# A change to a kernel

A Trainium2 kernel in Tile. Each change is traced through the code before it is run; then its result is given, and at the end why.

## The inputs

From the reference program:

~~~python
D_MODEL = 1024
BATCH = 1
SEQ = 512
DEPTH = 2
D_FF = 2816
N_HEADS = 16
N_KV_GROUPS = 2
HEADS_PER_GROUP = N_HEADS // N_KV_GROUPS
HEAD_DIM = 64
CMP_LEN = 32
CMP_STRIDE = 16
CMP_HIDDEN = 256
SEL_LEN = 64
N_SELECT = 16
WINDOW = 512
Q_BLOCK = 128
POOL_WINDOWS = (2, 4, 8, 16)
POOL_GROUP_DIM = 128
POOL_WIDTH = len(POOL_WINDOWS) * POOL_GROUP_DIM
N_BRANCHES = 2
Q_WIDTH = N_HEADS * HEAD_DIM
KV_WIDTH = N_KV_GROUPS * HEAD_DIM
N_NSA_GATES = 3 * N_HEADS
IN_SPLITS = (Q_WIDTH, KV_WIDTH, KV_WIDTH, KV_WIDTH, KV_WIDTH, KV_WIDTH, KV_WIDTH,
             N_NSA_GATES, POOL_WIDTH, N_BRANCHES * D_MODEL)
IN_WIDTH = sum(IN_SPLITS)
RMS_EPS = 1e-6
ALIBI_MAX_BIAS = 8.0
kernel_name = "hybrid_pool_nsa_macaron_gated"
_drawn_inputs = setup_inputs
def setup_inputs(seed: int = 0) -> dict:
    key = jax.random.key(seed)
    ks = jax.random.split(key, 24)
    def dense(k, shape, fan_in):
        return jax.random.normal(k, shape, jnp.float32) * (fan_in ** -0.5)
    def gain(k, shape):
        return 1.0 + 0.01 * jax.random.normal(k, shape, jnp.float32)
    L = DEPTH
    return {
        "x": jax.random.normal(ks[0], (BATCH, SEQ, D_MODEL), jnp.float32),
        "ffn1_norm": gain(ks[1], (L, D_MODEL)),
        "ffn1_w_gate": dense(ks[2], (L, D_MODEL, D_FF), D_MODEL),
        "ffn1_w_up": dense(ks[3], (L, D_MODEL, D_FF), D_MODEL),
        "ffn1_w_down": dense(ks[4], (L, D_FF, D_MODEL), D_FF),
        "mix_norm": gain(ks[5], (L, D_MODEL)),
        "w_in": dense(ks[6], (L, D_MODEL, IN_WIDTH), D_MODEL),
        "cmp_pos": 0.1 * jax.random.normal(ks[7], (L, CMP_LEN, HEAD_DIM), jnp.float32),
        "cmp_k_w1": dense(ks[8], (L, CMP_LEN * HEAD_DIM, CMP_HIDDEN), CMP_LEN * HEAD_DIM),
        "cmp_k_w2": dense(ks[9], (L, CMP_HIDDEN, HEAD_DIM), CMP_HIDDEN),
        "cmp_v_w1": dense(ks[10], (L, CMP_LEN * HEAD_DIM, CMP_HIDDEN), CMP_LEN * HEAD_DIM),
        "cmp_v_w2": dense(ks[11], (L, CMP_HIDDEN, HEAD_DIM), CMP_HIDDEN),
        "pool_w": dense(ks[12], (L, len(POOL_WINDOWS), POOL_GROUP_DIM, POOL_GROUP_DIM), POOL_GROUP_DIM),
        "pool_scale": 1.0 + 0.1 * jax.random.normal(ks[13], (L, POOL_WIDTH), jnp.float32),
        "w_branch_pool": dense(ks[14], (L, POOL_WIDTH, D_MODEL), POOL_WIDTH),
        "w_branch_nsa": dense(ks[15], (L, Q_WIDTH, D_MODEL), Q_WIDTH),
        "w_out": dense(ks[16], (L, D_MODEL, D_MODEL), D_MODEL),
        "ffn2_norm": gain(ks[17], (L, D_MODEL)),
        "ffn2_w_gate": dense(ks[18], (L, D_MODEL, D_FF), D_MODEL),
        "ffn2_w_up": dense(ks[19], (L, D_MODEL, D_FF), D_MODEL),
        "ffn2_w_down": dense(ks[20], (L, D_FF, D_MODEL), D_FF),
        "final_norm": gain(ks[21], (D_MODEL,)),
    }
def setup_inputs(seed=0):
    import zlib
    import numpy as np
    out = dict(_drawn_inputs(seed))
    spreads = {}
    factors = {'ffn1_norm': 8.0,
     'mix_norm': 7.584,
     'cmp_pos': 2.876,
     'ffn2_norm': 8.0,
     'final_norm': 5.479}
    for name, (base, spread) in spreads.items():
        noise = np.random.default_rng([zlib.crc32(name.encode()), seed]).standard_normal(out[name].shape)
        drawn = base * np.exp(spread * noise) if base else spread * noise
        out[name] = __import__('jax').numpy.asarray(drawn.astype(out[name].dtype))
    for name, factor in factors.items():
        out[name] = (out[name] * factor).astype(out[name].dtype)
    return out
~~~

## The kernel

This version passes the check below.

~~~python
from contextlib import ExitStack
import numpy as np
import concourse.bacc as _bacc
import concourse.bass as bass
import concourse.tile as tile
from concourse import mybir
from concourse.bass_utils import run_bass_kernel_spmd
from concourse.masks import make_identity
F32 = mybir.dt.float32
F32R = mybir.dt.float32r
AF = mybir.ActivationFunctionType
ALU = mybir.AluOpType
AX = mybir.AxisListType
P = 128
T = 512
TB = T // P
D = 1024
ND = D // P
DEPTH = 2
NFF = 2816 // P
H = 16
G = 2
DH = 64
NCMP = 31
EPS = 1e-6
MASKED = 1e30
OFF_KC, OFF_KS, OFF_KW, OFF_GATE = 1024, 1280, 1536, 1792
OFF_POOL, OFF_GP, OFF_GA = 1840, 2352, 3376
SLOPES = [float(np.float32(2.0 ** (-(h + 1) / 2))) for h in range(H)]
BANKS = {"mm": 2, "sc": 2, "pt": 3, "pv": 1}
FF_CHUNKS = ((0, 8), (8, 8), (16, 6))
ROWS = {"ffn1_norm": 0, "mix_norm": 16, "ffn2_norm": 32, "final_norm": 48,
        "pool_scale": 56, "cmp_pos": 64}
N_ROWS = 96
def f32(ap):
    return ap.bitcast(F32)
def bc(ap, axis, n):
    return ap.unsqueeze(axis).broadcast_to(
        list(ap.shape[:axis]) + [n] + list(ap.shape[axis:])
    )
class Trunk:
    def __init__(self, ctx, tc, io):
        self.tc, self.nc, self.io = tc, tc.nc, io
        self.dx = {}
        self.sb = ctx.enter_context(tc.tile_pool(name="sb", bufs=1))
        self.ps = ctx.enter_context(
            tc.tile_pool(name="ps", bufs=2, space=bass.MemoryType.PSUM)
        )
        self.dr = ctx.enter_context(
            tc.tile_pool(name="dr", bufs=1, space=bass.MemoryType.DRAM)
        )
    def unit(self, tag, bufs, dt=F32, name=None, shape=(P, T)):
        return self.sb.tile(list(shape), dt, tag=tag, bufs=bufs, name=name or tag)
    def whole(self, shape, name, bufs=1):
        n = int(np.prod(shape[1:]))
        t = self.unit(name, bufs, F32, name, (P, -(-n // 64) * 64))[:, :n]
        return t if len(shape) == 2 else t.rearrange("p (a b) -> p a b", a=shape[1])
    def s(self, name="s"):
        return self.unit("s", 5, F32, name)
    def pr(self, name="pr"):
        return self.unit("pr", 5, F32R, name)
    def big(self, dt, name):
        return self.unit("A", 3, dt, name, (P, 8, T))
    def sm(self, w, name="sm"):
        return self.unit("sm", 12, F32, name, (P, w))
    def bank(self, tag):
        return self.ps.tile([P, T], F32, tag=tag, bufs=BANKS[tag], name="ps_" + tag)
    def load(self, src, kt, cols):
        raw = self.unit("wr", 3, F32, "wr", (P, 2048))
        v = raw[:, : kt * cols].rearrange("p (k c) -> p k c", k=kt)
        self.nc.sync.dma_start(v, src.rearrange("(k p) c -> p k c", p=P))
        return v
    def wsplit(self, v):
        a, b = v.shape[1], v.shape[2]
        out = []
        for nm in ("wh", "wl"):
            t = self.unit("w", 6, F32R, nm, (P, 1024))
            out.append(t[:, : a * b].rearrange("p (a b) -> p a b", a=a))
        hi, lo = out
        self.split(hi, lo, v)
        return hi, lo
    def split(self, hi, lo, src):
        self.nc.scalar.activation(hi, src, AF.Copy)
        self.nc.vector.tensor_sub(lo, src, f32(hi))
    def mm3(self, out, terms, first=True, last=True):
        n = len(terms)
        for i, (lh, ll, rh, rl) in enumerate(terms):
            self.nc.tensor.matmul(out, lh, rh, start=first and i == 0, stop=False)
            self.nc.tensor.matmul(out, lh, rl, start=False, stop=False)
            self.nc.tensor.matmul(out, ll, rh, start=False,
                                  stop=last and i == n - 1)
    def proj(self, tag, w, act):
        out = self.bank(tag)
        hi, lo = w
        self.mm3(
            out,
            [(hi[:, k], lo[:, k], act[k][0], act[k][1]) for k in range(hi.shape[1])],
        )
        return out
    def constants(self):
        nc, io = self.nc, self.io
        const = self.whole
        self.ident = const((P, P), "ident")
        make_identity(nc, self.ident)
        self.ones = const((P, P), "ones")
        nc.vector.memset(self.ones, 1.0)
        small = const((P, 64), "small")
        self.mhalf, self.qcol, self.block = (small[:, a:b] for a, b in ((0, 4), (4, 12), (12, 14)))
        nc.vector.memset(self.mhalf, -0.5)
        self.cols = const((P, N_ROWS), "cols")
    def load_columns(self, names):
        nc, io = self.nc, self.io
        rows = self.s("rows")[:, :P]
        r0 = min(ROWS[nm] for nm in names)
        n = 0
        for nm in names:
            src = io[nm]
            if nm == "cmp_pos":
                src = src.rearrange("l (a b) c -> (l a) (b c)", b=2)
            elif nm == "final_norm":
                src = src.rearrange("(k c) -> k c", c=P)
            else:
                src = src.rearrange("l (k c) -> (l k) c", c=P)
            r = ROWS[nm] - r0
            n = max(n, r + src.shape[0])
            nc.scalar.dma_start(rows[r : r + src.shape[0]], src)
        pt = self.bank("pv")
        nc.tensor.transpose(pt[:, :n], rows[:n], self.ident[:n, :n])
        nc.vector.tensor_copy(self.cols[:, r0 : r0 + n], pt[:, :n])
    def constants2(self):
        nc = self.nc
        const = self.whole
        self.dist = const((P, T), "dist")
        nc.gpsimd.iota(self.dist, pattern=[[-1, T]], base=384, channel_multiplier=1,
                       allow_small_or_imprecise_dtypes=True)
        nc.gpsimd.affine_select(out=self.dist, in_=self.dist, pattern=[[-1, T]],
                                compare_op=ALU.is_ge, fill=MASKED, base=384,
                                channel_multiplier=1)
        self.distc = const((P, T), "distc")
        for j in range(4):
            sl = self.distc[32 * j : 32 * j + 32]
            nc.gpsimd.iota(sl, pattern=[[1, T]], base=-31, channel_multiplier=-16,
                           allow_small_or_imprecise_dtypes=True)
            nc.gpsimd.affine_select(out=sl, in_=sl, pattern=[[1, T]],
                                    compare_op=ALU.is_ge, fill=MASKED, base=-31,
                                    channel_multiplier=-16)
        for h in range(H):
            e = h % 2
            nc.gpsimd.memset(self.qcol[e * DH : e * DH + DH, h // 2 : h // 2 + 1],
                             -(DH ** -0.5) / SLOPES[h])
        nc.gpsimd.memset(self.block, 0.0)
        for j in range(4):
            nc.gpsimd.memset(self.block[32 * j : 32 * j + 32, j % 2 : j % 2 + 1], 1.0)
        self.ramp = const((P, 4, 16), "ramp")
        for g in range(4):
            for t in range(2 << g):
                nc.gpsimd.memset(self.ramp[:, g, t : t + 1],
                                 float(np.float32((2 << g) / (t + 1))))
    def gain(self, x, col):
        g = self.cols[:, col : col + 1]
        hi = self.unit("xg", 16, F32R, "xh")
        lo = self.unit("xg", 16, F32R, "xl")
        self.gained = (
            self.nc.scalar.activation(hi, x, AF.Copy, scale=g),
            self.nc.vector.scalar_tensor_tensor(lo, x, g, f32(hi), ALU.mult, ALU.subtract),
        )
        return hi, lo
    def norm_piece(self, d, x, row, split=True):
        nc = self.nc
        if d == 0:
            self.xnext = []
        if split:
            self.xnext.append(self.gain(x, row + d))
        if d == 0:
            self.acc = self.s("acc")
            nc.scalar.activation(self.acc, x, AF.Square)
        else:
            sq = self.s("sq")
            nc.scalar.activation(sq, x, AF.Square)
            nc.vector.tensor_add(self.acc, self.acc, sq)
        if d == ND - 1:
            self.xg, self.inv = self.xnext, None
    def stats(self):
        nc = self.nc
        st = self.bank("pv")
        for tb in range(TB):
            nc.tensor.matmul(st[:, 2 * tb : 2 * tb + 2], self.acc[:, tb * P : tb * P + P],
                             self.ones[:, :2], start=True, stop=True)
        self.inv_rms(st[:, : 2 * TB : 2])
        R = self.inv_rms_rows() if self.xg else None
        self.inv = (self.inv[0], R)
    @property
    def R(self):
        if self.inv is None:
            self.stats()
        return self.inv[1]
    @property
    def rcol(self):
        if self.inv is None:
            self.stats()
        return self.inv[0]
    def inv_rms(self, sums):
        v = self.sm(TB, "v")
        self.nc.vector.tensor_scalar(v, sums, 1.0 / D, EPS, ALU.mult, ALU.add)
        rcol = self.whole((P, TB), "rcol", 2)
        self.nc.gpsimd.tensor_tensor(rcol, v, self.mhalf, op=ALU.pow)
        self.inv = (rcol, None)
    def inv_rms_rows(self):
        nc = self.nc
        dg = self.s("dg").rearrange("p (b c) -> p b c", b=TB)
        nc.vector.tensor_mul(dg, bc(self.ident, 1, TB), bc(self.rcol, 2, P))
        rp = self.bank("pv")
        nc.tensor.matmul(rp, self.ones, dg.rearrange("p b c -> p (b c)"), start=True, stop=True)
        R = self.unit("R", 1, F32, "R")
        nc.vector.tensor_copy(R, rp)
        return R
    def run_steps(self, steps, nxt=0):
        fetches = [i for i, (f, _) in enumerate(steps) if f]
        for i, (_, run) in enumerate(steps):
            while nxt < len(fetches) and (nxt == 0 or fetches[nxt - 1] <= i):
                steps[fetches[nxt]][0]()
                nxt += 1
            run()
    def units(self, src, n, kt, cols, cut, use, rows=False, pre=None):
        steps = []
        per = (kt if rows else cols) // cut
        for b in range(n):
            box = {}
            for u in range(per):
                def fetch(b=b, u=u, box=box):
                    if u == 0:
                        box["raw"] = self.load(src(b), kt, cols)
                    raw, sl = box["raw"], slice(u * cut, u * cut + cut)
                    box[u] = self.wsplit(raw[:, sl] if rows else raw[:, :, sl])
                    if pre:
                        pre(b * per + u)
                def run(b=b, u=u, box=box):
                    use(b * per + u, box.pop(u))
                steps.append((fetch, run))
        return steps
    def ffn(self, wg, wu, wd, on_x):
        nc = self.nc
        steps = []
        for ci, (f0, nf) in enumerate(FF_CHUNKS):
            last = ci == len(FF_CHUNKS) - 1
            st = {"act": []}
            def cols(w, f0=f0):
                return lambda b: w[:, f0 * P + b * 256 : f0 * P + b * 256 + 256]
            def gate(i, w, st=st):
                g = self.proj("sc", w, self.xg)
                z = st[i] = self.s("z")
                nc.vector.tensor_mul(z, g, self.R)
                nc.scalar.activation(z, z, AF.Silu)
            def up(i, w, st=st):
                up = self.proj("pt", w, self.xg)
                if i % 4 == 0:
                    st["t"] = self.big(F32R, "act")
                z, u = st.pop(i), self.s("u")
                nc.vector.tensor_mul(u, up, self.R)
                nc.vector.tensor_mul(u, u, z)
                hi, lo = st["t"][:, i % 4], st["t"][:, 4 + i % 4]
                self.split(hi, lo, u)
                st["act"].append((hi, lo))
            def down(d, w, st=st, last=last):
                o = self.proj("mm", w, st["act"])
                x = self.x[d]
                nc.vector.scalar_tensor_tensor(x, o, 0.5, x, ALU.mult, ALU.add)
                if last:
                    on_x(d, x)
            g = self.units(cols(wg), nf // 2, 8, 256, P, gate)
            u = self.units(cols(wu), nf // 2, 8, 256, P, up)
            for i in range(0, nf, 2):
                steps += g[i : i + 2] + u[i : i + 2]
            steps += self.units(
                lambda b, f0=f0, nf=nf: wd[f0 * P : (f0 + nf) * P, b * 256 : b * 256 + 256],
                4, nf, 256, P, down)
        return steps
    def key_cmp_in(self, j, w):
        p = self.proj("mm", w, self.xg)
        xt = self.unit("pc", 2, F32, "Xc").rearrange("p (g t) -> p g t", g=G)
        for g in range(G):
            for par in range(2):
                rows = slice(g * DH, g * DH + DH)
                self.nc.vector.tensor_mul(xt[par * DH : par * DH + DH, g],
                                          p[rows, par::2], self.R[rows, par::2])
        self.Xc[j] = xt
    def keys(self, br, w):
        nc = self.nc
        p = self.proj("mm", w, self.xg)
        kk = self.s("kk")
        nc.vector.tensor_mul(kk, p, self.R)
        for g in range(G):
            same = slice(g * DH, g * DH + DH)
            other = slice(DH - g * DH, 2 * DH - g * DH)
            src, hi, lo = kk[same], self.KH[g], self.KL[g]
            nc.scalar.activation(hi[same, br], src, AF.Copy)
            nc.vector.tensor_sub(lo[same, br], src, f32(hi[same, br]))
            nc.scalar.activation(hi[other, br], src, AF.Copy)
            nc.vector.tensor_sub(lo[other, br], src, f32(hi[same, br]))
    def values(self, tb):
        nc = self.nc
        p = self.bank("mm")
        blk = slice(tb * P, tb * P + P)
        self.mm3(p[:, :304], [(xh[:, blk], xl[:, blk], self.wvh[:, k, :304],
                               self.wvl[:, k, :304]) for k, (xh, xl) in enumerate(self.xg)])
        pv = p[:, :256].rearrange("p (a c) -> p a c", a=4)
        r = self.rcol[:, tb : tb + 1]
        nc.scalar.activation(self.V[:, tb, :, 0], pv, AF.Copy, scale=r)
        nc.vector.scalar_tensor_tensor(self.V[:, tb, :, 1], pv, r,
                                       f32(self.V[:, tb, :, 0]), ALU.mult, ALU.subtract)
        nc.scalar.activation(self.gates[:, tb], p[:, 256:304], AF.Sigmoid, scale=r)
    def key_value_steps(self, l):
        nc = self.nc
        w_in = self.io["w_in"][l]
        self.Xc = [None, None]
        box = {}
        def fetch_kv(br):
            off = (OFF_KS, OFF_KW)[br]
            if br == 0:
                self.wvh, self.wvl = self.big(F32R, "wvh"), self.big(F32R, "wvl")
            raw = self.load(w_in[:, off : off + 256], 8, 256)
            box[br] = self.wsplit(raw[:, :, :P])
            c = slice(br * P, br * P + P)
            self.split(self.wvh[:, :, c], self.wvl[:, :, c], raw[:, :, P:])
            if br == 1:
                gr = self.s("gr")[:, : 8 * 48].rearrange("p (k c) -> p k c", k=8)
                nc.sync.dma_start(
                    gr, w_in[:, OFF_GATE : OFF_GATE + 48].rearrange("(k p) c -> p k c", p=P))
                self.split(self.wvh[:, :, 256:304], self.wvl[:, :, 256:304], gr)
        def run_kv(br):
            if br == 0:
                self.KH = [self.unit("K", 4, F32R, "KH", (P, 2, T)) for _ in range(G)]
                self.KL = [self.unit("K", 4, F32R, "KL", (P, 2, T)) for _ in range(G)]
            self.keys(br, box.pop(br))
        def run_v(tb):
            if tb == 0:
                self.V = self.unit("V", 1, F32R, "V", (P, TB, 4, 2, DH))
                self.gates = self.unit("gates", 1, F32, "gates", (P, TB, 48))
            self.values(tb)
        steps = self.units(lambda b: w_in[:, OFF_KC : OFF_KC + 256], 1, 8, 256, P, self.key_cmp_in)
        steps += [(lambda br=br: fetch_kv(br), lambda br=br: run_kv(br)) for br in range(2)]
        steps += [(None, lambda tb=tb: run_v(tb)) for tb in range(TB)]
        return steps
    def compress_steps(self, l, which):
        nc, io = self.nc, self.io
        w1 = io[("cmp_k_w1", "cmp_v_w1")[which]][l]
        w2 = io[("cmp_k_w2", "cmp_v_w2")[which]][l]
        pos = self.cols[:, ROWS["cmp_pos"] + 16 * l : ROWS["cmp_pos"] + 16 * l + 16]
        st = {}
        def blocks(i):
            X = self.Xc[which]
            bl = self.s("bl")[:, :256].rearrange("p (k m) -> p k m", k=4)
            nc.vector.memset(bl[:, :, 62:], 0.0)
            b4 = bl[:, :, :62].rearrange("p k (g n) -> p k g n", g=G)
            for g in range(G):
                src = bass.AP(tensor=X.tensor, offset=X[:, g, 4 * i : 4 * i + 1].offset,
                              ap=[list(X.ap[0]), [1, 4], [8, NCMP]])
                nc.vector.tensor_add(b4[:, :, g], src, bc(pos[:, 4 * i : 4 * i + 4], 2, NCMP))
            hl = self.pr("blk").rearrange("p (k r m) -> p k r m", k=4, r=2)
            self.split(hl[:, :, 0], hl[:, :, 1], bl)
            st[i] = hl.rearrange("p k r m -> p k (r m)")
        def use(i, w):
            if i == 0:
                st["hid"] = self.bank("sc")
            bl = st.pop(i)
            for k in range(4):
                for part in range(2):
                    nc.tensor.matmul(st["hid"][:, :256], bl[:, k], w[part][:, k],
                                     start=i + k + part == 0, stop=i == 3 and k == 3 and part == 1)
        steps = self.units(lambda b: w1[b * 1024 : b * 1024 + 1024], 2, 8, 256, 4, use, rows=True,
                           pre=blocks)
        steps.append((None, lambda: self.compress_out(w2, st["hid"], which)))
        return steps
    def compress_out(self, w2, hid, which):
        nc = self.nc
        hs = self.s("hs")[:62, :256]
        nc.scalar.activation(hs, hid[64:126, :256], AF.Copy)
        nc.vector.tensor_add(hs, hid[:62, :256], hs)
        nc.scalar.activation(hs, hs, AF.Gelu_apprx_tanh)
        tp = self.bank("pt")
        for c in range(2):
            nc.tensor.transpose(tp[:, c * 62 : c * 62 + 62], hs[:, c * P : c * P + P],
                                self.ident[:62, :62])
        w2r = self.s("w2r")[:, :128].rearrange("p (c d) -> p c d", c=2)
        nc.sync.dma_start(w2r, w2.rearrange("(c p) d -> p c d", p=P))
        w2h, w2l = self.pr("w2h"), self.pr("w2l")
        if which == 0:
            hh, hl = self.pr("hh")[:, :124], self.pr("hl")[:, :124]
            self.split(hh, hl, tp[:, :124])
            w2h, w2l = (w[:, :256].rearrange("p (c r d) -> p c r d", c=2, r=2)
                        for w in (w2h, w2l))
            self.split(w2h, w2l, bc(w2r, 2, 2))
            kp = self.bank("pv")
            self.mm3(kp[:, :62], [
                (w2h[:, c].rearrange("p r d -> p (r d)"), w2l[:, c].rearrange("p r d -> p (r d)"),
                 hh[:, c * 62 : c * 62 + 62], hl[:, c * 62 : c * 62 + 62]) for c in range(2)])
            self.Kc = []
            for g in range(G):
                kc = self.unit("Kc", 2, F32R, "Kc", (P, 2, 224))
                nc.gpsimd.memset(f32(kc), 0.0)
                self.split(kc[:, 0, 96:127], kc[:, 1, 96:127], kp[:, g * NCMP : g * NCMP + NCMP])
                self.Kc.append(kc)
            return
        hh, hl = (self.pr(n).rearrange("p (a j n) -> p a j n", a=4, j=4) for n in ("hh", "hl"))
        nc.gpsimd.memset(f32(hh), 0.0)
        nc.gpsimd.memset(f32(hl), 0.0)
        src = bc(tp[:, :124].rearrange("p (a n) -> p a n", a=4), 2, 4)
        for a in range(4):
            self.split(hh[:, a, :, :NCMP], hl[:, a, :, :NCMP], src[:, a])
        w2h, w2l = (w[:, :128].rearrange("p (c d) -> p c d", c=2) for w in (w2h, w2l))
        self.split(w2h, w2l, w2r)
        self.Vc = []
        for g in range(G):
            vp = self.bank("pv")
            self.mm3(vp[:, :DH], [
                (hh[:, 2 * c + g].rearrange("p j n -> p (j n)"),
                 hl[:, 2 * c + g].rearrange("p j n -> p (j n)"), w2h[:, c], w2l[:, c])
                for c in range(2)])
            vm = self.s("vm")[:, :128].rearrange("p (j d) -> p j d", j=2)
            nc.vector.tensor_mul(vm, bc(vp[:, :DH], 1, 2), bc(self.block, 2, DH))
            vc = self.unit("Vc", 2, F32R, "Vc", (P, 2, 2, DH))
            self.split(vc[:, :, 0], vc[:, :, 1], vm)
            self.Vc.append(vc)
    def pool_weights(self, l):
        nc = self.nc
        pw = self.s("pw").rearrange("p (g c) -> p g c", g=4)
        nc.sync.dma_start(pw, self.io["pool_w"][l].rearrange("g c d -> c g d"))
        self.pwh, self.pwl = (self.wvh[:, i : i + 4, 384:] for i in (0, 4))
        self.split(self.pwh, self.pwl, pw)
        self.mixed = self.big(F32R, "mixed")
    def pool_unit(self, l, g, w):
        nc = self.nc
        if g == 0:
            self.pool_weights(l)
        p = self.proj("mm", w, self.xg)
        u = self.s("u")
        nc.vector.tensor_mul(u, p, self.R)
        a = u
        for st in range(g + 1):
            sh = 1 << st
            b = self.s("win")
            nc.vector.tensor_copy(b[:, :sh], a[:, :sh])
            nc.vector.tensor_add(b[:, sh:], a[:, sh:], a[:, : T - sh])
            a = b
        n = 2 << g
        nc.vector.tensor_mul(a[:, :n], a[:, :n], self.ramp[:, g, :n])
        nc.vector.scalar_tensor_tensor(a, a, 1.0 / n, u, ALU.mult, ALU.subtract)
        dh, dl = self.pr("dh"), self.pr("dl")
        self.split(dh, dl, a)
        self.delta[g] = (dh, dl)
    def pool_mix(self, l, g):
        nc = self.nc
        dh, dl = self.delta.pop(g)
        p = self.bank("mm")
        self.mm3(p, [(self.pwh[:, g], self.pwl[:, g], dh, dl)])
        sc = self.cols[:, ROWS["pool_scale"] + 4 * l + g : ROWS["pool_scale"] + 4 * l + g + 1]
        hi, lo = self.mixed[:, g], self.mixed[:, 4 + g]
        nc.scalar.activation(hi, p, AF.Copy, scale=sc)
        nc.vector.scalar_tensor_tensor(lo, p, sc, f32(hi), ALU.mult, ALU.subtract)
    def query_unit(self, m, w):
        nc = self.nc
        p = self.proj("mm", w, self.xg)
        qn = self.s("qn")
        nc.vector.scalar_tensor_tensor(qn, p, self.qcol[:, m : m + 1], self.R, ALU.mult, ALU.mult)
        for e in range(2):
            q = self.unit("x", 8, F32R, "q")
            me, other = slice(e * DH, e * DH + DH), slice(DH - e * DH, 2 * DH - e * DH)
            nc.scalar.activation(q[me], qn[me], AF.Copy)
            nc.vector.tensor_sub(q[other], qn[me], f32(q[me]))
            self.qs[2 * m + e] = q
    def cmp_probs(self, qd):
        nc = self.nc
        kc = self.Kc[qd // 2]
        sp = self.bank("sc")
        for j in range(4):
            for part in range(2):
                nc.tensor.matmul(sp, kc[:, part, 96 - 32 * j : 224 - 32 * j], self.qs[4 * qd + j],
                                 start=j + part == 0, stop=j == 3 and part == 1)
        st = self.s("st")
        nc.vector.tensor_add(st, sp, self.distc)
        tp = self.bank("pt")
        for qb in range(TB):
            nc.tensor.transpose(tp[:, qb * P : qb * P + P], st[:, qb * P : qb * P + P], self.ident)
        t3 = tp.rearrange("p (a n) -> p a n", n=32)
        m = self.sm(16, "mc")
        nc.vector.tensor_reduce(m, t3, axis=AX.X, op=ALU.min)
        nc.vector.tensor_scalar(m, m, 1e20, None, ALU.min)
        e = self.s("ec")
        e3 = e.rearrange("p (a n) -> p a n", n=32)
        nc.vector.tensor_sub(e3, t3, bc(m, 2, 32))
        for j in range(4):
            ej = e3[:, j::4]
            nc.scalar.activation(ej, ej, AF.Exp, scale=-SLOPES[4 * qd + j])
        c = self.sm(16, "cc")
        nc.vector.tensor_reduce(c, e3, axis=AX.X, op=ALU.add)
        nc.vector.tensor_scalar(c, c, 1e-30, None, ALU.max)
        nc.vector.reciprocal(c, c)
        c3 = c.rearrange("p (b j) -> p b j", j=4)
        nc.vector.tensor_mul(c3, c3, self.gates[:, :, 12 * qd : 12 * qd + 12 : 3])
        nc.gpsimd.tensor_mul(e3, e3, bc(c, 2, 32))
        tp = self.bank("pt")
        for qb in range(TB):
            nc.tensor.transpose(tp[:, qb * P : qb * P + P], e[:, qb * P : qb * P + P], self.ident)
        self.pc[qd] = []
        for e in range(2):
            pc = self.unit("pc", 2, F32R, "pc")
            me, other = slice(e * DH, e * DH + DH), slice(DH - e * DH, 2 * DH - e * DH)
            nc.scalar.activation(pc[me], tp[me], AF.Copy)
            nc.vector.tensor_sub(pc[other], tp[me], f32(pc[me]))
            self.pc[qd].append(pc)
    def head_probs(self, h):
        nc = self.nc
        g, q = h // 8, self.qs.pop(h)
        m, c = self.sm(8, "m"), self.sm(8, "c")
        probs = self.probs[h] = {}
        def slot():
            i = self.tpos % 16
            self.tpos += 1
            return self.tbuf[i // 8][:, i % 8]
        def softmax_num(t, sp, i, nk):
            nc.vector.tensor_tensor_reduce(t, sp, self.dist[:, T - nk :], SLOPES[h], 3e38,
                                           ALU.add, ALU.min, m[:, i : i + 1])
            nc.scalar.activation(t, t, AF.Exp, scale=-1.0, bias=m[:, i : i + 1],
                                 accum_out=c[:, i : i + 1])
        for qb in range(TB):
            nk = P * (qb + 1)
            qq = q[:, qb * P : qb * P + P]
            if qb < 2:
                sp = self.bank("sc")[:, : 2 * nk]
                for i, K in enumerate((self.KH[g], self.KL[g])):
                    nc.tensor.matmul(sp, qq, K[:, :, :nk], start=i == 0, stop=i == 1)
                t2 = slot()[:, : 2 * nk].rearrange("p (r k) -> p r k", r=2)
                s2 = sp.rearrange("p (r k) -> p r k", r=2)
                for br in range(2):
                    softmax_num(t2[:, br], s2[:, br], 2 * qb + br, nk)
                    probs[qb, br] = t2[:, br]
            else:
                for br in range(2):
                    sp = self.bank("sc")[:, :nk]
                    for i, K in enumerate((self.KH[g], self.KL[g])):
                        nc.tensor.matmul(sp, qq, K[:, br, :nk], start=i == 0, stop=i == 1)
                    t = slot()[:, :nk]
                    softmax_num(t, sp, 2 * qb + br, nk)
                    probs[qb, br] = t
            ci = c[:, 2 * qb : 2 * qb + 2]
            nc.vector.reciprocal(ci, ci)
            nc.vector.tensor_mul(ci, ci, self.gates[:, qb, 3 * h + 1 : 3 * h + 3])
            for br in range(2):
                t = probs[qb, br]
                nc.vector.tensor_scalar(t, t, ci[:, br : br + 1], None, ALU.mult)
    def head_out(self, h):
        nc = self.nc
        g, probs = h // 8, self.probs.pop(h)
        ops = []
        for br in range(2):
            for kbs in ((0,), (1,), (2, 3)):
                tp = self.bank("pt")
                w, place = 0, []
                for kb in kbs:
                    place.append((kb, w))
                    for qb in range(kb, TB):
                        nc.tensor.transpose(tp[:, w : w + P],
                                            probs[qb, br][:, kb * P : kb * P + P], self.ident)
                        w += P
                ph, pl = self.pr("ph"), self.pr("pl")
                self.split(ph[:, :w], pl[:, :w], tp[:, :w])
                for kb, w0 in place:
                    n = T - kb * P
                    for pp in (ph, pl):
                        ops.append((self.V[:, kb, 2 * br + g].rearrange("p a d -> p (a d)"),
                                    pp[:, w0 : w0 + n], n))
        ops.append((self.Vc[g][:, h % 2].rearrange("p a d -> p (a d)"),
                    self.pc[h // 4][h % 4 // 2], T))
        out = self.bank("pv")
        for i, (lhsT, rhs, n) in enumerate(ops):
            nc.tensor.matmul(out[:, T - n :], lhsT, rhs, start=i == 0, stop=i == len(ops) - 1)
        tmp = self.s("otmp")
        nc.scalar.activation(tmp[:DH], out[DH:], AF.Copy)
        r = (h % 2) * DH
        nc.vector.tensor_add(self.o[r : r + DH, h // 2], out[:DH], tmp[:DH])
    def mixer(self, l, on_x):
        nc, io = self.nc, self.io
        w_in = io["w_in"][l]
        def scratch(name):
            return self.dr.tile([ND, P, T], F32, tag=f"{name}{l}", name=f"{name}{l}")
        dx, dP, dB, dA = (scratch(n) for n in ("dx", "dP", "dB", "dA"))
        self.dx[l] = dx
        self.qs, self.pc, self.probs, self.delta = {}, {}, {}, {}
        def win(off):
            return lambda b: w_in[:, off + b * 256 : off + b * 256 + 256]
        def gate_to(dst):
            def use(d, w):
                p = self.proj("mm", w, self.xg)
                z = self.s("z")
                nc.vector.tensor_mul(z, p, self.R)
                nc.sync.dma_start(dst[d], z)
            return use
        def branch_pool(i, w):
            mixed = [(self.mixed[:, g], self.mixed[:, 4 + g]) for g in range(4)]
            for j in range(2):
                c = slice(j * P, j * P + P)
                p = self.proj("mm", (w[0][:, :, c], w[1][:, :, c]), mixed)
                z = self.s("bp")
                nc.scalar.activation(z, p, AF.Copy)
                nc.sync.dma_start(dB[2 * i + j], z)
        def pairs(off, use):
            return self.units(win(off), 4, 8, 256, P, use)
        q = pairs(0, self.query_unit)
        gp, ga = pairs(OFF_GP, gate_to(dP)), pairs(OFF_GA, gate_to(dA))
        u = self.units(win(OFF_POOL), 2, 8, 256, P, lambda g, w: self.pool_unit(l, g, w))
        bp = self.units(lambda b: io["w_branch_pool"][l][:, b * T : b * T + T], 2, 4, T, 256,
                        branch_pool)
        steps = self.key_value_steps(l)
        ck, cv = self.compress_steps(l, 0), self.compress_steps(l, 1)
        mix = [(None, lambda g=g: self.pool_mix(l, g)) for g in range(4)]
        steps += [ck[0], u[0], ck[1], u[1], ck[2], mix[0], u[2], ck[3], mix[1], u[3], cv[0],
                  mix[2], q[0], cv[1], ck[4], mix[3], q[1], cv[2], bp[0], cv[3], bp[1], cv[4],
                  bp[2]]
        def start():
            self.tbuf, self.tpos = [self.big(F32, "tbuf") for _ in range(2)], 0
            self.o = self.big(F32, "o")
        steps += [bp[3], (None, start)]
        fill = [gp[0:1] + q[2:3], gp[1:2] + q[3:4], gp[2:3], gp[3:4],
                gp[4:5] + q[4:5], gp[5:6] + q[5:6], gp[6:7], gp[7:8],
                ga[0:1] + q[6:7], ga[1:2] + q[7:8], ga[2:3], ga[3:4],
                ga[4:5], ga[5:6], ga[6:7], ga[7:8]]
        for h in range(H):
            if h % 4 == 0:
                steps.append((None, lambda h=h: self.cmp_probs(h // 4)))
            steps.append((None, lambda h=h: self.head_probs(h)))
            if h:
                steps.append((None, lambda h=h: self.head_out(h - 1)))
            steps += fill[h]
        steps.append((None, lambda: self.head_out(H - 1)))
        oh, merged, streams, nx = [], [], {}, [None] * ND
        box = {}
        def split_out():
            for k in range(ND):
                hi, lo = self.unit("xg", 16, F32R, "oh"), self.unit("xg", 16, F32R, "ol")
                self.split(hi, lo, self.o[:, k])
                oh.append((hi, lo))
            box["mh"], box["ml"] = self.big(F32R, "mh"), self.big(F32R, "ml")
        steps.append((None, split_out))
        def pre_nsa(d):
            tiles = [self.s(n) for n in ("sA", "sP", "bP")]
            for t, src in zip(tiles, (dA, dP, dB)):
                nc.sync.dma_start(t, src[d])
            for t in tiles[:2]:
                nc.scalar.activation(t, t, AF.Sigmoid)
            nc.gpsimd.tensor_mul(tiles[2], tiles[2], tiles[1])
            streams[d] = tiles
        def branch_nsa(d, w):
            p = self.proj("mm", w, oh)
            sA, _, mP = streams.pop(d)
            nc.vector.tensor_mul(sA, p, sA)
            nc.vector.tensor_add(sA, sA, mP)
            hi, lo = box["mh"][:, d], box["ml"][:, d]
            self.split(hi, lo, sA)
            merged.append((hi, lo))
        def pre_out(d):
            nx[d] = self.unit("x", 8, F32, "x")
            nc.sync.dma_start(nx[d], dx[d])
        def out(d, w):
            p = self.proj("mm", w, merged)
            nc.vector.tensor_add(nx[d], p, nx[d])
            on_x(d, nx[d])
            if d == ND - 1:
                self.x = nx
        def cols(name):
            return lambda b: io[name][l][:, b * 256 : b * 256 + 256]
        steps += self.units(cols("w_branch_nsa"), 4, 8, 256, P, branch_nsa, pre=pre_nsa)
        steps += self.units(cols("w_out"), 4, 8, 256, P, out, pre=pre_out)
        return steps
    def run(self):
        nc, io = self.nc, self.io
        xin = self.big(F32, "xin").rearrange("p k t -> p (k t)").rearrange(
            "p (b c) -> p b c", b=TB)
        self.constants()
        self.load_columns(["ffn1_norm"])
        steps = self.steps()
        for i in range(4):
            nc.sync.dma_start(
                xin[:, :, i * 256 : i * 256 + 256],
                io["x"][0, :, i * 256 : i * 256 + 256].rearrange("(b p) c -> p b c", p=P),
            )
            if i == 1:
                steps[0][0]()
        self.x, self.xg = [], []
        tps = []
        for d in range(ND):
            tp = self.bank(("mm", "sc", "pt", "mm", "sc", "pt", "pt", "pv")[d])
            for tb in range(TB):
                nc.tensor.transpose(tp[:, tb * P : tb * P + P],
                                    xin[:, tb, d * P : d * P + P], self.ident)
            self.xg.append(self.gain(tp, ROWS["ffn1_norm"] + d))
            tps.append(tp)
        ms = self.sm(TB, "ms")
        sq = self.big(F32, "sq").rearrange("p k t -> p (k t)")[:, :D]
        with self.tc.issue_after(self.gained[0].ins), self.tc.issue_after(self.gained[1].ins):
            for d, tp in enumerate(tps):
                xt = self.unit("x", 8, F32, "x")
                if d in (1, 4, 7):
                    nc.scalar.activation(xt, tp, AF.Copy)
                else:
                    nc.vector.tensor_copy(xt, tp)
                self.x.append(xt)
            steps[1][0]()
            for tb in range(TB):
                nc.scalar.activation(sq, xin[:, tb], AF.Square, accum_out=ms[:, tb : tb + 1])
            steps[2][0]()
        self.inv_rms(ms)
        self.inv = (self.inv[0], self.inv_rms_rows())
        self.load_columns(["mix_norm", "ffn2_norm", "final_norm", "pool_scale", "cmp_pos"])
        self.constants2()
        self.run_steps(steps, 3)
        self.stats()
        for d in range(ND):
            g = ROWS["final_norm"] + d
            nc.vector.tensor_scalar(self.x[d], self.x[d], self.cols[:, g : g + 1], None, ALU.mult)
        ot = [self.big(F32, "ot").rearrange("p k t -> p (k t)") for _ in range(2)]
        for tb in range(TB):
            row = ot[tb // 2][:, (tb % 2) * D : (tb % 2) * D + D]
            r = self.rcol[:, tb : tb + 1]
            for i in range(2):
                tp = self.bank(("mm", "sc", "pt", "mm", "sc", "pt", "pt", "mm")[2 * tb + i])
                for j in range(4):
                    nc.tensor.transpose(tp[:, j * P : j * P + P],
                                        self.x[4 * i + j][:, tb * P : tb * P + P], self.ident)
                dst = row[:, i * T : i * T + T]
                if i == 0:
                    nc.scalar.activation(dst, tp, AF.Copy, scale=r)
                else:
                    nc.vector.tensor_scalar(dst, tp, r, None, ALU.mult)
                nc.sync.dma_start(io["out"][0, tb * P : tb * P + P, i * T : i * T + T], dst)
    def steps(self):
        io = self.io
        steps = []
        for l in range(DEPTH):
            final = l == DEPTH - 1
            def to_mix(d, x, l=l):
                self.norm_piece(d, x, ROWS["mix_norm"] + 8 * l)
                self.nc.sync.dma_start(self.dx[l][d], x)
            def to_ffn2(d, x, l=l):
                self.norm_piece(d, x, ROWS["ffn2_norm"] + 8 * l)
            def to_next(d, x, l=l, final=final):
                self.norm_piece(d, x, ROWS["ffn1_norm"] + 8 * (l + 1), split=not final)
            f1, f2 = ([io[f"{n}_w_{m}"][l] for m in ("gate", "up", "down")]
                      for n in ("ffn1", "ffn2"))
            steps += self.ffn(*f1, to_mix) + self.mixer(l, to_ffn2) + self.ffn(*f2, to_next)
        return steps
def trunk(tc, io):
    with ExitStack() as ctx:
        Trunk(ctx, tc, io).run()
def kernel(**inputs):
    arrays = {n: np.ascontiguousarray(a) for n, a in inputs.items()}
    nc = _bacc.Bacc("TRN2", target_bir_lowering=False, num_devices=1)
    io = {
        n: nc.dram_tensor(f"in_{n}_dram", a.shape, mybir.dt.from_np(a.dtype),
                          kind="ExternalInput").ap()
        for n, a in arrays.items()
    }
    io["out"] = nc.dram_tensor("out_0_dram", arrays["x"].shape,
                               mybir.dt.from_np(arrays["x"].dtype), kind="ExternalOutput").ap()
    with tile.TileContext(nc) as tc:
        trunk(tc, io)
    r = run_bass_kernel_spmd(nc, [{f"in_{n}_dram": a for n, a in arrays.items()}], core_ids=[0])
    return r.results[0]["out_0_dram"]
~~~

## The check

Each version is built for the chip and then run in the instruction-level simulator with its race detector on. The run must end, and the outputs must be finite and agree with the reference within bounds. A version can fail by a data race, a semaphore race, a deadlock, NaN or inf, wrong values, a read of memory that it has not written, or a refusal by the build. The simulator fills memory that was never written with NaN and refuses most reads of bytes that still belong to an earlier tile. Tile gives a tile its slot at its first write; tiles of one tag take their slots in the order in which the code first writes them, while other ready work may be reordered; a deadlock over slots is found when the kernel is built. The race detector takes semaphore waits and drains, with what follows from them, as order. Queue order serves between TensorE's matmuls and transposes, except in the row-tile case below; on another engine it does not order a compute instruction's write after an earlier compute instruction's read, whatever the distance. It also counts as data races, when nothing orders them, two engines on one PSUM bank and 32-partition quadrant, reads included; two matmuls from different row tiles of one tiling mode into one bank and quadrant; and two Pool instructions in which different Q7 cores both read or both write the same 16 partitions, the cores being counted from each operand's start partition. A wait on an engine's compute instruction covers its earlier compute instructions. Most reads of SBUF or PSUM bytes last written under another tensor's name are refused, padding included.

## Change 1, to the kernel above

~~~diff
--- before.py
+++ after.py
@@ -27,7 +27,7 @@
 OFF_KC, OFF_KS, OFF_KW, OFF_GATE = 1024, 1280, 1536, 1792
 OFF_POOL, OFF_GP, OFF_GA = 1840, 2352, 3376
 SLOPES = [float(np.float32(2.0 ** (-(h + 1) / 2))) for h in range(H)]
-BANKS = {"mm": 2, "sc": 2, "pt": 3, "pv": 1}
+BANKS = {"mm": 2, "sc": 3, "pt": 2, "pv": 1}
 FF_CHUNKS = ((0, 8), (8, 8), (16, 6))
 ROWS = {"ffn1_norm": 0, "mix_norm": 16, "ffn2_norm": 32, "final_norm": 48,
         "pool_scale": 56, "cmp_pos": 64}
@@ -396,9 +396,12 @@
                  hh[:, c * 62 : c * 62 + 62], hl[:, c * 62 : c * 62 + 62]) for c in range(2)])
             self.Kc = []
             for g in range(G):
-                kc = self.unit("Kc", 2, F32R, "Kc", (P, 2, 224))
+                kc = self.unit("Kc", 2, F32R, "Kc", (P, 2, 192))
                 nc.gpsimd.memset(f32(kc), 0.0)
-                self.split(kc[:, 0, 96:127], kc[:, 1, 96:127], kp[:, g * NCMP : g * NCMP + NCMP])
+                for e in range(2):
+                    rows, c = slice(e * DH, e * DH + DH), 64 + 32 * e
+                    self.split(kc[rows, 0, c : c + NCMP], kc[rows, 1, c : c + NCMP],
+                               kp[rows, g * NCMP : g * NCMP + NCMP])
                 self.Kc.append(kc)
             return
         hh, hl = (self.pr(n).rearrange("p (a j n) -> p a j n", a=4, j=4) for n in ("hh", "hl"))
@@ -462,20 +465,15 @@
         p = self.proj("mm", w, self.xg)
         qn = self.s("qn")
         nc.vector.scalar_tensor_tensor(qn, p, self.qcol[:, m : m + 1], self.R, ALU.mult, ALU.mult)
-        for e in range(2):
-            q = self.unit("x", 8, F32R, "q")
-            me, other = slice(e * DH, e * DH + DH), slice(DH - e * DH, 2 * DH - e * DH)
-            nc.scalar.activation(q[me], qn[me], AF.Copy)
-            nc.vector.tensor_sub(q[other], qn[me], f32(q[me]))
-            self.qs[2 * m + e] = q
+        qh, ql = (self.unit("x", 8, F32R, n) for n in ("qh", "ql"))
+        self.split(qh, ql, qn)
+        self.qs[m] = qh, ql
     def cmp_probs(self, qd):
         nc = self.nc
         kc = self.Kc[qd // 2]
         sp = self.bank("sc")
-        for j in range(4):
-            for part in range(2):
-                nc.tensor.matmul(sp, kc[:, part, 96 - 32 * j : 224 - 32 * j], self.qs[4 * qd + j],
-                                 start=j + part == 0, stop=j == 3 and part == 1)
+        self.mm3(sp, [(kc[:, 0, 64 - 64 * e : 192 - 64 * e], kc[:, 1, 64 - 64 * e : 192 - 64 * e],
+                       *self.qs[2 * qd + e]) for e in range(2)])
         st = self.s("st")
         nc.vector.tensor_add(st, sp, self.distc)
         tp = self.bank("pt")
@@ -508,46 +506,49 @@
             nc.scalar.activation(pc[me], tp[me], AF.Copy)
             nc.vector.tensor_sub(pc[other], tp[me], f32(pc[me]))
             self.pc[qd].append(pc)
-    def head_probs(self, h):
-        nc = self.nc
-        g, q = h // 8, self.qs.pop(h)
-        m, c = self.sm(8, "m"), self.sm(8, "c")
-        probs = self.probs[h] = {}
-        def slot():
-            i = self.tpos % 16
-            self.tpos += 1
-            return self.tbuf[i // 8][:, i % 8]
-        def softmax_num(t, sp, i, nk):
-            nc.vector.tensor_tensor_reduce(t, sp, self.dist[:, T - nk :], SLOPES[h], 3e38,
-                                           ALU.add, ALU.min, m[:, i : i + 1])
-            nc.scalar.activation(t, t, AF.Exp, scale=-1.0, bias=m[:, i : i + 1],
-                                 accum_out=c[:, i : i + 1])
+    def pair_probs(self, m):
+        nc = self.nc
+        g, (qh, ql) = m // 4, self.qs.pop(m)
+        KH, KL = self.KH[g], self.KL[g]
+        heads = []
+        for j in range(2):
+            h = 2 * m + j
+            probs = self.probs[h] = {}
+            heads.append((h, probs, self.sm(8, "m"), self.sm(8, "c")))
+            for br in range(2):
+                i = 4 * (m % 2) + 2 * j + br
+                chunk = self.tbuf[i // 3][:, i % 3 * 1280 : i % 3 * 1280 + 1280]
+                w = 0
+                for qb in range(TB):
+                    probs[qb, br] = chunk[:, w : w + P * (qb + 1)]
+                    w += P * (qb + 1)
+        def scores(qb, brs):
+            nk = P * (qb + 1)
+            sps = [self.bank("sc")[:, : len(brs) * nk].rearrange("p (r k) -> p r k", r=len(brs))
+                   for _ in range(2)]
+            for i, (q, K) in enumerate(((qh, KH), (qh, KL), (ql, KH))):
+                for j, sp in enumerate(sps):
+                    rows = slice(j * DH, j * DH + DH)
+                    nc.tensor.matmul(sp, q[rows, qb * P : qb * P + P],
+                                     K[rows, brs[0] : brs[-1] + 1, :nk], start=i == 0, stop=i == 2)
+            for r, br in enumerate(brs):
+                i = 2 * qb + br
+                for (h, probs, mi, c), sp in zip(heads, sps):
+                    t = probs[qb, br]
+                    nc.vector.tensor_tensor_reduce(t, sp[:, r], self.dist[:, T - nk :], SLOPES[h],
+                                                   3e38, ALU.add, ALU.min, mi[:, i : i + 1])
+                    nc.scalar.activation(t, t, AF.Exp, scale=-1.0, bias=mi[:, i : i + 1],
+                                         accum_out=c[:, i : i + 1])
         for qb in range(TB):
-            nk = P * (qb + 1)
-            qq = q[:, qb * P : qb * P + P]
-            if qb < 2:
-                sp = self.bank("sc")[:, : 2 * nk]
-                for i, K in enumerate((self.KH[g], self.KL[g])):
-                    nc.tensor.matmul(sp, qq, K[:, :, :nk], start=i == 0, stop=i == 1)
-                t2 = slot()[:, : 2 * nk].rearrange("p (r k) -> p r k", r=2)
-                s2 = sp.rearrange("p (r k) -> p r k", r=2)
-                for br in range(2):
-                    softmax_num(t2[:, br], s2[:, br], 2 * qb + br, nk)
-                    probs[qb, br] = t2[:, br]
-            else:
-                for br in range(2):
-                    sp = self.bank("sc")[:, :nk]
-                    for i, K in enumerate((self.KH[g], self.KL[g])):
-                        nc.tensor.matmul(sp, qq, K[:, br, :nk], start=i == 0, stop=i == 1)
-                    t = slot()[:, :nk]
-                    softmax_num(t, sp, 2 * qb + br, nk)
-                    probs[qb, br] = t
-            ci = c[:, 2 * qb : 2 * qb + 2]
-            nc.vector.reciprocal(ci, ci)
-            nc.vector.tensor_mul(ci, ci, self.gates[:, qb, 3 * h + 1 : 3 * h + 3])
-            for br in range(2):
-                t = probs[qb, br]
-                nc.vector.tensor_scalar(t, t, ci[:, br : br + 1], None, ALU.mult)
+            for brs in ((0, 1),) if qb < 2 else ((0,), (1,)):
+                scores(qb, brs)
+        for h, probs, _, c in heads:
+            nc.vector.reciprocal(c, c)
+            c3 = c.rearrange("p (b r) -> p b r", r=2)
+            nc.vector.tensor_mul(c3, c3, self.gates[:, :, 3 * h + 1 : 3 * h + 3])
+            for (qb, br), t in probs.items():
+                i = 2 * qb + br
+                nc.vector.tensor_scalar(t, t, c[:, i : i + 1], None, ALU.mult)
     def head_out(self, h):
         nc = self.nc
         g, probs = h // 8, self.probs.pop(h)
@@ -577,13 +578,17 @@
         tmp = self.s("otmp")
         nc.scalar.activation(tmp[:DH], out[DH:], AF.Copy)
         r = (h % 2) * DH
-        nc.vector.tensor_add(self.o[r : r + DH, h // 2], out[:DH], tmp[:DH])
+        if r == 0:
+            self.o = self.s("o")
+        nc.vector.tensor_add(self.o[r : r + DH], out[:DH], tmp[:DH])
+        if r and h < H - 1:
+            nc.sync.dma_start(self.dO[h // 2], self.o)
     def mixer(self, l, on_x):
         nc, io = self.nc, self.io
         w_in = io["w_in"][l]
         def scratch(name):
             return self.dr.tile([ND, P, T], F32, tag=f"{name}{l}", name=f"{name}{l}")
-        dx, dP, dB, dA = (scratch(n) for n in ("dx", "dP", "dB", "dA"))
+        dx, dP, dB, dA, self.dO = (scratch(n) for n in ("dx", "dP", "dB", "dA", "dO"))
         self.dx[l] = dx
         self.qs, self.pc, self.probs, self.delta = {}, {}, {}, {}
         def win(off):
@@ -617,8 +622,7 @@
                   mix[2], q[0], cv[1], ck[4], mix[3], q[1], cv[2], bp[0], cv[3], bp[1], cv[4],
                   bp[2]]
         def start():
-            self.tbuf, self.tpos = [self.big(F32, "tbuf") for _ in range(2)], 0
-            self.o = self.big(F32, "o")
+            self.tbuf = [self.big(F32, "tbuf").rearrange("p k t -> p (k t)") for _ in range(3)]
         steps += [bp[3], (None, start)]
         fill = [gp[0:1] + q[2:3], gp[1:2] + q[3:4], gp[2:3], gp[3:4],
                 gp[4:5] + q[4:5], gp[5:6] + q[5:6], gp[6:7], gp[7:8],
@@ -627,17 +631,24 @@
         for h in range(H):
             if h % 4 == 0:
                 steps.append((None, lambda h=h: self.cmp_probs(h // 4)))
-            steps.append((None, lambda h=h: self.head_probs(h)))
-            if h:
-                steps.append((None, lambda h=h: self.head_out(h - 1)))
+            if h % 2 == 0:
+                steps.append((None, lambda h=h: self.pair_probs(h // 2)))
+            if h > 1:
+                steps.append((None, lambda h=h: self.head_out(h - 2)))
             steps += fill[h]
-        steps.append((None, lambda: self.head_out(H - 1)))
+        for h in (H - 2, H - 1):
+            steps.append((None, lambda h=h: self.head_out(h)))
         oh, merged, streams, nx = [], [], {}, [None] * ND
         box = {}
+        dO = self.dO
         def split_out():
             for k in range(ND):
                 hi, lo = self.unit("xg", 16, F32R, "oh"), self.unit("xg", 16, F32R, "ol")
-                self.split(hi, lo, self.o[:, k])
+                o = self.o
+                if k < ND - 1:
+                    o = self.s("ob")
+                    nc.sync.dma_start(o, dO[k])
+                self.split(hi, lo, o)
                 oh.append((hi, lo))
             box["mh"], box["ml"] = self.big(F32R, "mh"), self.big(F32R, "ml")
         steps.append((None, split_out))
~~~

### Trace

1. Hunks in order.
 - `BANKS`: `sc` goes 2 to 3, `pt` 3 to 2. The total stays 8.
 - `compress_out`: `Kc` is (P, 2, 192), filled per 64-row half.
 - `query_unit`/`cmp_probs`: one `qh`, `ql` pair per m in tag `x`, and an `mm3` over two pairs.
 - `head_probs` becomes `pair_probs`: two heads, K=64 matmuls, chunks in three `tbuf` tiles, four `sm` tiles.
 - `head_out`: `self.o` moves to tag `s` and is stored to `self.dO`.
 - `mixer`: DRAM scratch `dO`, three `tbuf` in tag `A`, `head_out` lags by two.
 - `split_out`: reloads `dO[k]` for k<7.

2. Which users of `pt` hold several tiles at once? `proj("pt", ...)`, `cmp_probs`, `compress_out` and `head_out` hold one or two. `run()` differs: `tp = self.bank(("mm", "sc", "pt", "mm", "sc", "pt", "pt", "pv")[d])` takes `pt` at d=2, 5 and 6, and `tps.append(tp)` keeps every tile for the later copies. No hunk touches that tuple. Counts: mm 2 of 2, sc 2 of 3, pt 3 of 2, pv 1 of 1.

3. Can the third `pt` tile get a bank? d=2 takes one `pt` bank and d=5 the other. The transposes of d=6 need one of these released. The last access of tile 2 is its `nc.vector.tensor_copy(xt, tp)` (2 is not in (1, 4, 7)); that of tile 5 is also a vector copy. Both sit inside `with self.tc.issue_after(self.gained[0].ins), self.tc.issue_after(self.gained[1].ins)`. `self.gained` then holds the two instructions of the last `gain`, d=7, and its second is the vector `scalar_tensor_tensor`. So the copies of 2 and 5 come after gain 7's `lo` on VectorE.

4. Might gain 7 run ahead of d=6? Its transposes write bank `pv`, free once `load_columns` has copied out of it, so TensorE may take them before those of d=6. But gain 7 first-writes two tiles of tag `xg`, and so does gain 6. Tiles of one tag are first written in code order, so gain 7's `xh` and `xl` follow gain 6's. Gain 6 reads `tp` of d=6, which waits for a `pt` bank. The circle is: transposes 6, release of tile 2 or 5, vector copy, gain 7, gain 6, transposes 6. The sixteen `xg` slots do not help, since order is what binds. Nothing breaks the circle on any schedule, and the spare third `sc` bank is not asked for here.

5. `Kc` windows. Keys sit at rows 0-63, columns 64-94, and rows 64-127, columns 96-126. For e=0 the window 64:192 puts them at output rows 0-30 and 32-62, heads j=0 and 1. For e=1 the window 0:128 gives rows 64-94 and 96-126, heads 2 and 3. The memset covers the rest. The indices agree with `distc` and with `self.qs[2 * qd + e]`.

6. Scores. `keys` writes `hi[same]` and `hi[other]` from one `src`, and the same for `lo`, so both 64-row halves hold the key of group g. `q[rows]` with `K[rows]` gives head 2m+j, in terms qh·KH, qh·KL and ql·KH. The output is at most 2*256 = 512 columns, one bank.

7. Row tiles. j=0 and j=1 are different row tiles; do they meet in one bank? Each call takes two `sc` tiles, so never within a call. With three banks a bank passes from j=0 to j=1 in the next call: 0,1 then 2,0 then 1,2. The new matmul waits for the VectorE read of the old tile, `tensor_tensor_reduce(t, sp[:, r], ...)`, which itself waited for the old matmuls. That orders the two row tiles.

8. Chunks. m=0: i=0..3 lands in tbuf 0,0,0,1; m=1: i=4..7 in 1,1,2,2. The end is 2*1280+1280 = 3840 of 4096, and 128+256+384+512 = 1280. Pair m+2 rewrites pair m's chunks at h=2m+4, after `head_out(2m)` at 2m+2 and `head_out(2m+1)` at 2m+3. `start` follows `bp[3]`, the last use of `mixed`. All eight columns of `c` are written before `reciprocal`.

9. Tag `x`. q4 at fill[4] reuses q0's slots, last read by `pair_probs(0)`; q7 at fill[9] reuses q3's, read at h=6. `cmp_probs(3)` at h=12 finds qs[6] and qs[7]. Sound.

10. Tag `s`, 5 slots. At the tail, `pre_nsa(0)` is fetched before the last `ga` run: three tiles, plus `o` and `otmp` make 5. In `split_out` `ob` takes the place of `otmp`. `sP` is released after the gpsimd multiply, so `pre_nsa(1)` finds room once `o` has been split. No circle.

11. Who writes `dO[k]` before `nc.sync.dma_start(o, dO[k])`? `steps()` calls `self.mixer(l, ...)` for l=0 and l=1 before any step runs, so `self.dO` ends as the tile `dO1`. `head_out` looks up `self.dO[h // 2]` when it is run, so layer 0's outputs go to `dO1`. `split_out` captured the local `dO = self.dO` at construction, so in layer 0 it reads `dO0`, which nobody writes. That is a second real fault, a read of memory never written. `dx` escapes it through `self.dx[l]`. Layer 1 reads `dO1` and is consistent.

12. Weighing. Two faults stand. The circle over `pt` lies at the very start of the kernel, holds on every schedule, and would be found when slots are allotted at build, before the simulator could load from `dO0`. How the builder treats a DRAM tile that is only read cannot be told from the printed lines; a refusal there while tracing is the main way this forecast could miss. The expected first failure is a build-time deadlock on the third `pt` bank in `run()`.

Verdict before the run: it deadlocks (chance of passing: 2 in 100).

### Result

The version deadlocked.

~~~text
DeadlockException: Deadlock detected!
Tile Kc_12346 (needed by I-12347, InstMemset from kernel.py::400) is waiting for a slot of tag 'Kc' (without tag= or offset=, a tile's tag is its name) of pool 'sb' (bufs=2); all of that tag's slots are held by Kc_3228, Kc_3234.
Tile ps_pt_153 (needed by I-154, InstMatmult from kernel.py::704) is waiting for a slot of tag 'pt' of pool 'ps' (bufs=2); all of that tag's slots are held by ps_pt_117, ps_pt_144.
Tile wr_455 (needed by I-456, InstDMACopy from kernel.py::71) is waiting for a slot of tag 'wr' (without tag= or offset=, a tile's tag is its name) of pool 'sb' (bufs=3); all of that tag's slots are held by wr_197, wr_387, wr_91.
If the tiles on a line above must be live at the same time, raise bufs= for their tag or give some of them another tag.
  line 775, in kernel: with tile.TileContext(nc) as tc:
~~~

## Trying a fix

Steps 2 to 4: `ps_pt_153` is d=6's tile, `ps_pt_117` and `ps_pt_144` those of d=2 and d=5, with bufs=2. The `Kc` and `wr` lines are likely work stalled behind it. Step 11's `dO` slip is mended too: `start` now binds each layer's tile.

~~~diff
--- before.py
+++ after.py
@@ -589,5 +589,5 @@
         def scratch(name):
             return self.dr.tile([ND, P, T], F32, tag=f"{name}{l}", name=f"{name}{l}")
-        dx, dP, dB, dA, self.dO = (scratch(n) for n in ("dx", "dP", "dB", "dA", "dO"))
+        dx, dP, dB, dA, dO = (scratch(n) for n in ("dx", "dP", "dB", "dA", "dO"))
         self.dx[l] = dx
         self.qs, self.pc, self.probs, self.delta = {}, {}, {}, {}
@@ -624,4 +624,5 @@
         def start():
             self.tbuf = [self.big(F32, "tbuf").rearrange("p k t -> p (k t)") for _ in range(3)]
+            self.dO = dO
         steps += [bp[3], (None, start)]
         fill = [gp[0:1] + q[2:3], gp[1:2] + q[3:4], gp[2:3], gp[3:4],
@@ -641,5 +642,4 @@
         oh, merged, streams, nx = [], [], {}, [None] * ND
         box = {}
-        dO = self.dO
         def split_out():
             for k in range(ND):
@@ -700,5 +700,5 @@
         tps = []
         for d in range(ND):
-            tp = self.bank(("mm", "sc", "pt", "mm", "sc", "pt", "pt", "pv")[d])
+            tp = self.bank(("mm", "sc", "pt", "mm", "sc", "pt", "sc", "pv")[d])
             for tb in range(TB):
                 nc.tensor.transpose(tp[:, tb * P : tb * P + P],
~~~

The eight tiles of `run()` now take mm 2, sc 3, pt 2 and pv 1, exactly `BANKS`, so no transpose there waits for a copy. `start` runs before each layer's first `head_out`, so stores and loads name the same `dO`. The main risk is a hidden fault: tag `s` peaks at 5 of 5 near `split_out`, and `cmp_probs` keeps one of two `pt` banks while `pc` waits for `head_out`. Recounted, both leave room. Chance of passing: 83 in 100.

The patched version passed the check.

The pass confirms that the circle over `pt` is gone and that no other fault stops the check; the patched version was not run on a chip. The patch cures the fault and gives up no part of the change. The `dO` hunks were not run alone. One slip: "no transpose there waits for a copy" overlooks d=7, whose `pv` bank waits for the `tensor_copy` in `load_columns`.

## Why change 1 failed

Two rules decide the case. Tiles of one tag are first written in code order, which the check states, and a tile keeps its slot until its last access, which the `issue_after` block puts behind the last gain. Before the change, `"pt": 3` gave d=6 a bank of its own.

The second fault, `dO`, rests on a Python rule: an attribute is looked up when a step runs, and both `mixer` calls come before any step.

On a chip. The build stops while the instructions are being ordered, so no program exists and nothing reaches a chip.

The trace in hindsight. Steps 2 to 4 decided it, and they hold: the bank count, the `issue_after` edge and the `xg` order.

Step 11's second fault follows from the code. It was never run by itself, since the build stopped earlier; in the patched version `start` binds each layer's own tile before that layer's first `head_out`.

Step 10's count for `ob` in tag `s` was run, because the patched version keeps `ob` there, and the pass supports it. The pass also supports steps 5 to 9, whose lines the patch leaves as they are, except that `start` gains one.

To carry over. When a change takes a PSUM bank from one tag, recount every place that holds several tiles of that tag at once, hand-written tag tuples in untouched code included, and check whether anything, such as an `issue_after` edge, delays their release past a later tile of the same tag.
